# A change to a kernel

A Trainium2 kernel in Tile. Each change is traced through the code before it is run; then its result is given, and at the end why.

## The inputs

From the reference program:

~~~python
D_MODEL = 2048
BATCH = 1
SEQ = 256
DEPTH = 2
HEAD_DIM = 128
N_MIX_HEADS = D_MODEL // HEAD_DIM
N_MIXERS = 4
GROUP_HEADS = N_MIX_HEADS // N_MIXERS
GROUP_W = GROUP_HEADS * HEAD_DIM
MIX_W = N_MIXERS * GROUP_W
BLOCK_Q = 128
ROPE_THETA = 500000.0
FOX_HEADS = GROUP_HEADS
MLA_HEADS = GROUP_HEADS
MLA_Q_RANK = 384
MLA_KV_RANK = 256
MLA_NOPE = 128
MLA_ROPE = 64
MLA_V = 128
SGU_GROUPS = GROUP_HEADS
SGU_CH = HEAD_DIM
SGU_CHUNK = 128
DIFF_HEADS = GROUP_HEADS
DIFF_D = HEAD_DIM // 2
DIFF_ROT = DIFF_D // 4
MEM_LEN = 256
CROSS_HEADS = 4
CROSS_HEAD_DIM = 128
CROSS_W = CROSS_HEADS * CROSS_HEAD_DIM
FFN_HIDDEN = ((8 * D_MODEL // 3 + 255) // 256) * 256
EPS = 1e-6
IN_SIZES = (GROUP_W, GROUP_W, GROUP_W, FOX_HEADS,
            MLA_Q_RANK, MLA_KV_RANK, MLA_ROPE,
            2 * GROUP_W,
            GROUP_W, GROUP_W, GROUP_W)
N_IN = 3 * GROUP_W + FOX_HEADS + MLA_Q_RANK + MLA_KV_RANK + MLA_ROPE + 2 * GROUP_W + 3 * GROUP_W
F32 = jnp.float32
~~~

The reference program's inputs, by name, type and shape:

~~~text
x: float32 [1, 256, 2048]
mem: float32 [1, 256, 2048]
positions: int32 [1, 256]
g_mix: float32 [2, 2048]
w_in: float32 [2, 2048, 4804]
b_f: float32 [2, 4]
g_cq: float32 [2, 384]
g_ckv: float32 [2, 256]
w_uq: float32 [2, 384, 768]
w_ukv: float32 [2, 256, 1024]
sgu_ln_g: float32 [2, 512]
sgu_ln_b: float32 [2, 512]
w_s: float32 [2, 4, 128, 128]
b_s: float32 [2, 4, 128]
lam_q1: float32 [2, 64]
lam_k1: float32 [2, 64]
lam_q2: float32 [2, 64]
lam_k2: float32 [2, 64]
g_diff: float32 [2, 128]
w_o: float32 [2, 2048, 2048]
g_mem: float32 [2048]
g_cross: float32 [2, 2048]
w_cq: float32 [2, 2048, 512]
w_ck: float32 [2, 2048, 512]
w_cv: float32 [2, 2048, 512]
w_co: float32 [2, 512, 2048]
g_ffn: float32 [2, 2048]
w_gate: float32 [2, 2048, 5632]
w_up: float32 [2, 2048, 5632]
w_down: float32 [2, 5632, 2048]
g_final: float32 [2048]
~~~

## The kernel

This version passes the check below. Parts that the changes do not touch are left out, as marked.

~~~python
import math
from collections import deque
from contextlib import ExitStack
import numpy as np
import concourse.bass as bass
import concourse.tile as tile
from concourse import mybir
from concourse.masks import make_identity
F32 = mybir.dt.float32
F32R = mybir.dt.float32r
I32 = mybir.dt.int32
AF = mybir.ActivationFunctionType
ALU = mybir.AluOpType
AX = mybir.AxisListType
PSUM = bass.MemoryType.PSUM
P = 128
T = 2
S = T * P
D = 2048
L = 2
EPS = 1e-6
NC = 4
NEG = -3.0e38
FFN = 5632
NCH = FFN // 512
COLS = dict(
# ... lines 27 to 29 left out
SLOTS = 21
AHEAD = 3
LEAD = 8
O_ORDER = [4, 5, 6, 7, 12, 13, 14, 15, 0, 1, 2, 3, 8, 9, 10, 11]
RAWS = 4
POOLED = ("wco", "wo", "cq", "fk", "fv")
PI_LO = float(np.nextafter(np.float32(np.pi), np.float32(0)))
MAGIC = 1.5 * 2.0 ** 23
def _two_pi_parts():
    def cut(v, bits):
        m, e = math.frexp(v)
        return math.ldexp(math.floor(m * 2 ** bits), e - bits)
    c1 = cut(2 * math.pi, 12)
    c2 = cut(2 * math.pi - c1, 12)
    c3 = float(np.float32(2 * math.pi - c1 - c2))
    return c1, c2, c3
def _freqs():
    f = [500000.0 ** (-i / r) for r in (64, 16) for i in range(0, r, 2)]
    return np.broadcast_to(np.array(f, np.float64).astype(np.float32), (P, 40)).copy()
class Task:
    def __init__(self, gen, deps=()):
        self.gen, self.done, self.deps = gen, False, deps
    def step(self):
        if not self.done:
            try:
                next(self.gen)
            except StopIteration:
                self.done = True
    def drain(self):
        for t in self.deps:
            t.drain()
        while not self.done:
            self.step()
class Until:
    def __init__(self, task, cond):
        self.task, self.cond = task, cond
    def drain(self):
        while not self.cond():
            self.task.step()
class Split:
    def __init__(self, n):
        self.parts, self.tasks, self.lazy = [None] * n, [[] for _ in range(n)], None
        self.late = None
    def prepare(self, k):
        if self.lazy is not None:
            self.lazy[k].drain()
    def need(self, k):
        for t in self.tasks[k // 4]:
            t.drain()
        if self.late is not None and k >= 2:
            self.late.drain()
    def hi(self, k):
        return self.parts[k // 4][0][:, k % 4, :]
    def lo(self, k):
        return self.parts[k // 4][1][:, k % 4, :]
class Group:
    def __init__(self, name, blocks, ncols, xs, turned, done, ks=None, last=False, begin=None, hold=0):
        self.name, self.blocks, self.ncols, self.xs, self.turned, self.done = name, blocks, ncols, xs, turned, done
        self.ks = list(range(sum(k for _, k in blocks))) if ks is None else ks
        self.last, self.begin, self.hold = last, begin, hold
        self.ps = None
class Unit:
    def __init__(self, group, block, k0, n, i):
        self.group, self.block, self.k0, self.n, self.i = group, block, k0, n, i
class Block:
    def __init__(self, src, cols):
        self.src, self.cols, self.raw = src, cols, None
class Kernel:
    def __init__(self, ctx, tc, a, out):
        self.tc, self.nc, self.a, self.out = tc, tc.nc, a, out
        pool = lambda n, b, **k: ctx.enter_context(tc.tile_pool(name=n, bufs=b, **k))
        self.const = pool("const", 1)
        self.xpool = pool("xpool", 1)
        self.raw = pool("raw", RAWS)
        self.whl = pool("whl", 5)
        self.slots = pool("slots", SLOTS)
# ... lines 106 to 111 left out
    def slot(self, name, dtype=F32, shape=(P, 4, 256)):
        return self.slots.tile(list(shape), dtype, tag="slot", name=name)
    def split_tile(self, name):
        return (self.slot(name + "_hi", F32R), self.slot(name + "_lo", F32R))
    def bank(self, name):
        return self.psa.tile([P, 512], F32, tag="att", name=name)
    def tbank(self, name):
        return self.pst.tile([P, 512], F32, tag="tp", name=name)
    def sm(self, name, n, bufs=None):
        return self.small.tile([P, n], F32, tag=f"sm_{name}", name=name, bufs=bufs)
    def soon(self, gen, deps=()):
        t = Task(gen, deps)
        self.urgent.append(t)
        return t
    def later(self, gen):
        def f():
            yield
            yield from gen
        t = Task(f())
        self.background.append(t)
        return t
    @staticmethod
    def wait(*tasks):
        while not all(t.done for t in tasks):
            yield
    def step(self):
        for t in list(self.urgent):
            t.step()
        self.urgent = [t for t in self.urgent if not t.done]
        for t in list(self.background)[:2]:
            t.step()
        self.background = deque(t for t in self.background if not t.done)
    def high(self, src, hi, scale=None):
        if scale is None:
            self.nc.scalar.copy(hi, src)
        else:
            self.nc.scalar.activation(hi, src, AF.Identity, bias=0.0, scale=scale)
    def low(self, src, hi, lo, scale=None, eng=None):
        if scale is None:
            (eng or self.nc.vector).tensor_tensor(out=lo, in0=src, in1=hi.bitcast(F32), op=ALU.subtract)
        else:
            self.nc.vector.scalar_tensor_tensor(out=lo, in0=src, scalar=scale, in1=hi.bitcast(F32), op0=ALU.mult, op1=ALU.subtract)
    def split(self, src, hi, lo, scale=None, eng=None):
        self.high(src, hi, scale)
        self.low(src, hi, lo, scale, eng)
    def split_turned(self, tv, part, j0, gains):
        n = tv.shape[1]
        for i in range(n):
            self.high(tv[:, i, :], part[0][:, j0 + i, :], gains[:, i : i + 1])
        for i in range(n):
            self.low(tv[:, i, :], part[0][:, j0 + i, :], part[1][:, j0 + i, :], gains[:, i : i + 1])
    def drive(self, groups):
        units, held = [], []
        for g in groups:
            i, own = 0, []
            for src, kper in g.blocks:
                b = Block(src, kper * g.ncols)
                step = 1 if not units and not own else 1024 // g.ncols if g.ncols in (256, 512) else 2
                for k0 in range(0, kper, step):
                    n = min(step, kper - k0)
                    own.append(Unit(g, b, k0, n, i))
                    i += n
            if g.hold:
# ... lines 175 to 179 left out
        for i, u in enumerate(units):
            while ready < min(len(units), i + 1 + AHEAD):
                self.convert(units[ready])
                ready += 1
            if u.i == 0 and u.group.begin is not None:
                u.group.begin()
            if u.group.last and u.i >= len(u.group.ks) - LEAD:
                if u.i == len(u.group.ks) - LEAD:
                    for t in range(T):
                        for v in units[i:]:
                            self.multiply_natural(v, [t])
                        u.group.done(u.group.ps, t)
                continue
            if u.group.turned:
# ... lines 194 to 196 left out
            if u.i + u.n == len(u.group.ks):
                u.group.done(u.group.ps)
            self.step()
    def convert(self, u):
        nc, b, nw = self.nc, u.block, u.n * u.group.ncols
        at = self.blocks_.index(b)
        while self.fetched < min(len(self.blocks_), at + RAWS):
            f = self.blocks_[self.fetched]
            f.raw = self.raw.tile([P, 2048], F32, tag="raw", name="raw")
            if self.fetched in self.with_block:
                for i, c in enumerate(range(0, f.cols, nw // u.n)):
                    self.with_block[self.fetched](i)
                    nc.sync.dma_start(f.raw[:, c : c + nw // u.n], f.src[:, c : c + nw // u.n])
            else:
                nc.sync.dma_start(f.raw[:, : f.cols], f.src)
            self.fetched += 1
        for i in range(u.n):
            u.group.xs.prepare(u.group.ks[u.i + i])
        u.hi = self.whl.tile([P, 1024], F32R, tag="whi", name="whi")
        u.lo = self.whl.tile([P, 1024], F32R, tag="wlo", name="wlo")
        self.split(b.raw[:, u.k0 * u.group.ncols : u.k0 * u.group.ncols + nw], u.hi[:, :nw], u.lo[:, :nw], eng=nc.gpsimd if u.group.name in POOLED and u.i % 4 == 0 else None)
    def operands(self, u):
        g = u.group
        if g.ps is None:
            if g.last:
                g.ps = [self.bank(g.name) for _ in range(T)]
            else:
                w = self.psw.tile([P, 2, 512], F32, tag="w", name=g.name)
                g.ps = [w[:, i, :] for i in range(2)]
        for i in range(u.n):
            g.xs.need(g.ks[u.i + i])
            yield u.i + i, g.ks[u.i + i], u.hi[:, i * g.ncols : (i + 1) * g.ncols], u.lo[:, i * g.ncols : (i + 1) * g.ncols]
    def multiply_natural(self, u, ts):
        g, mm = u.group, self.nc.tensor.matmul
        for i, k, wh, wl in self.operands(u):
            for t in ts:
                o = g.ps[t][:, : g.ncols]
                xh, xl = g.xs.hi(k)[:, t * P : (t + 1) * P], g.xs.lo(k)[:, t * P : (t + 1) * P]
                mm(o, xh, wh, start=(i == 0), stop=False)
                mm(o, xh, wl, start=False, stop=False)
                mm(o, xl, wh, start=False, stop=(i == len(g.ks) - 1))
    def multiply_turned(self, u):
        g, mm = u.group, self.nc.tensor.matmul
        nj = g.ncols // P
        for i, k, wh, wl in self.operands(u):
            for j in range(nj):
                o = g.ps[j // 2][:, (j % 2) * S : (j % 2 + 1) * S]
                end = i == len(g.ks) - 1 and (j % 2 == 1 or j == nj - 1)
                h, l = wh[:, j * P : (j + 1) * P], wl[:, j * P : (j + 1) * P]
                mm(o, h, g.xs.hi(k), start=(i == 0 and j % 2 == 0), stop=False)
                mm(o, h, g.xs.lo(k), start=False, stop=False)
                mm(o, l, g.xs.hi(k), start=False, stop=end)
    def blocks(self, name, l, g=None, kper=4):
        ap = self.a[name][l] if g is None else self.a[name][l, g]
        return [(ap[b], kper) for b in range(ap.shape[0])]
    def power(self, dst, src, n):
        self.nc.gpsimd.tensor_tensor(out=dst, in0=src, in1=self.mhalf[:, :n], op=ALU.pow)
    def rms(self, sumsq, n, width, name):
        v = self.sm(name + "v", n)
        self.nc.vector.tensor_scalar(v[:], sumsq, 1.0 / width, EPS, ALU.mult, ALU.add)
        r = self.sm(name, n)
        self.power(r[:], v[:], n)
        return r
    def square_sum(self, src, acc):
        junk = self.work.tile([P, 512], F32, tag="junk", name="junk", bufs=1)
        self.nc.scalar.activation(junk[:, : src.shape[-1]], src, AF.Square, accum_out=acc)
    def new_norm(self, name):
        stats = self.const.tile([P, T * NC], F32, name=name + "st")
        return Split(NC), stats[:].rearrange("p (t c) -> p t c", t=T)
    def norm_chunk(self, st, c, g, name, early):
        nc, xs, stats, xc = self.nc, st[0], st[1], self.x[c]
        part = xs.parts[c] = self.split_tile(name)
        for t in range(T):
            self.square_sum(xc[:, t, :], stats[:, t, c : c + 1])
        st[4] += 1
        yield
        yield
        if early:
            raw = self.slot("xT")
            yield from self.turn_blocks(xc[:], raw)
        for b in range(2):
            tv = raw[:, 2 * b : 2 * b + 2, :] if early else self.turn(xc, 2 * b, 2, "xT")
            self.split_turned(tv, part, 2 * b, self.gains[:, g, 4 * c + 2 * b : 4 * c + 2 * b + 2])
            yield
    def finish_norm(self, stats, name, res):
        ss = self.sm(name + "ss", T)
        self.nc.vector.tensor_reduce(ss[:], stats[:], AX.X, ALU.add)
        res.append(self.rms(ss[:], T, D, name))
        yield
    def spread(self, r, name, rb):
        nc = self.nc
        dg = self.work.tile([P, S], F32, tag="diag", name="diag", bufs=1)
        for t in range(T):
            nc.vector.tensor_scalar(dg[:, t * P : (t + 1) * P], self.ident[:], r[:, t : t + 1], None, ALU.mult)
        yield
        ps = self.bank(name + "ps")
        nc.tensor.matmul(ps[:, :S], self.ones[:], dg[:], start=True, stop=True)
        nc.scalar.copy(rb[:], ps[:, :S])
    @staticmethod
    def twice(ap):
        return ap.unsqueeze(1).to_broadcast([P, 2, S])
# ... lines 298 to 310 left out
    def times(self, r, scale):
        if scale is None:
            return r
        rs = self.sm("rs", T)
        self.nc.vector.tensor_scalar(rs[:], r[:], scale, None, ALU.mult)
        return rs
    def out_natural(self, ps, lo, n, dst, r=None):
        nc = self.nc
        for t in range(T):
            o, i = dst[:, t, :], ps[t][:, lo : lo + n]
            if r is None:
                nc.scalar.copy(o, i)
            else:
                nc.scalar.mul(o, i, r[:, t : t + 1])
    def turn(self, nat, j0, n, name):
        tp = self.tbank(name)
        for j in range(n):
            for t in range(T):
                self.nc.tensor.transpose(tp[:, j * S + t * P : j * S + (t + 1) * P], nat[:, t, (j0 + j) * P : (j0 + j + 1) * P], self.ident[:])
        return tp[:].rearrange("p (j s) -> p j s", j=2)[:, :n, :]
    def turn_blocks(self, nat, dst, n=4):
        src = nat.rearrange("p t (c b i) -> p t c b i", c=4, b=4)
        for i in range(16):
            a, b = i % 4, i // 4
            o = dst[32 * b : 32 * b + 32].rearrange("p c (t a j) -> p t c a j", t=T, a=4)
            self.nc.vector.transpose(o[:, :, :, a, :], src[32 * a : 32 * a + 32, :, :, b, :])
            if i % n == n - 1:
                yield
    def scores(self, pairs, name="s"):
        ps = self.bank(name)
        first = True
        for q, off, nk in ((1, 0, S), (0, S, P)):
            for n, (x, y) in enumerate(pairs):
                if x.dtype == F32R:
                    nk = S
                self.nc.tensor.matmul(ps[:, off : off + nk], x[:, q * P : (q + 1) * P], y[:, :nk], start=first, stop=(q == 0 and n == len(pairs) - 1))
                first = False
        return ps
    def soft(self, ps, name):
        nc = self.nc
        p = self.work.tile([P, 512], F32, tag="p", name=name + "p", bufs=6)
# ... lines 352 to 362 left out
    def inverse(self, sums):
        inv = self.sm("inv", 2, bufs=4)
        self.nc.vector.reciprocal(inv[:], sums[:])
        return inv
    def normalise(self, p, inv):
        for i, (off, nk) in enumerate(((0, S), (S, P))):
            self.nc.vector.tensor_scalar(p[:, off : off + nk], p[:, off : off + nk], inv[:, i : i + 1], None, ALU.mult)
    def turn_p(self, p, name):
        nc = self.nc
        ps = self.tbank(name)
        nc.tensor.transpose(ps[:, 0:P], p[:, S : S + P], self.ident[:])
        nc.tensor.transpose(ps[:, P : 2 * P], p[:, 0:P], self.ident[:])
        nc.tensor.transpose(ps[:, 2 * P : 3 * P], p[:, P : 2 * P], self.ident[:])
        pt = self.work.tile([P, 384], F32, tag="pt", name=name + "t", bufs=3)
        nc.scalar.copy(pt[:], ps[:, :384])
        return pt
    def attend(self, h, pairs, v, y, name):
# ... lines 380 to 388 left out
        o = self.bank(name + "o")
        nc.tensor.matmul(o[:, 0:S], v[:, 0, h * P : (h + 1) * P], pt[:, 0:S], start=True, stop=False)
        nc.tensor.matmul(o[:, P:S], v[:, 1, h * P : (h + 1) * P], pt[:, S : S + P], start=False, stop=True)
        self.split(o[:, :S], y[0][:, h, :], y[1][:, h, :])
    def attend_diff(self, h, l, dq, dk, dv, on, ss):
        nc = self.nc
        maps = [self.bank("d%ds" % (i + 1)) for i in range(2)]
        for q, off, nk in ((1, 0, S), (0, S, P)):
            for i, ps in enumerate(maps):
                r = slice(64 * i, 64 * i + 64)
                nc.tensor.matmul(ps[:, off : off + nk], dq[r, h, q * P : (q + 1) * P], dk[r, h, :nk], start=(q == 1), stop=(q == 0))
        (p1, s1), (p2, s2) = [self.soft(ps, "d%d" % (i + 1)) for i, ps in enumerate(maps)]
        yield
        yield
        self.normalise(p1, self.inverse(s1))
        c2 = self.sm("c2", 2)
        nc.vector.tensor_scalar(c2[:], self.inverse(s2)[:], self.neglam[:, l : l + 1], None, ALU.mult)
        for i, (off, nk) in enumerate(((0, S), (S, P))):
            nc.vector.scalar_tensor_tensor(out=p1[:, off : off + nk], in0=p2[:, off : off + nk], scalar=c2[:, i : i + 1], in1=p1[:, off : off + nk], op0=ALU.mult, op1=ALU.add)
        yield
        yield
        yield
        pt = self.turn_p(p1, "dpt")
        yield
        yield
        o = self.bank("do")
        hs = slice(h * P, (h + 1) * P)
        nc.tensor.matmul(o[:, 0:P], pt[:, 0:P], dv[:, 0, hs], start=True, stop=False)
        nc.tensor.matmul(o[:, P:S], pt[:, P:S], dv[:, 0, hs], start=False, stop=False)
        nc.tensor.matmul(o[:, P:S], pt[:, S : S + P], dv[:, 1, hs], start=False, stop=True)
        nc.vector.tensor_copy(on[:, :, hs], o[:, :S].rearrange("p (t d) -> p t d", t=T))
        yield
        for t in range(T):
            self.square_sum(on[:, t, hs], ss[:, 4 * t + h : 4 * t + h + 1])
    def finish_diff(self, l, heads, on, ss, y):
        nc = self.nc
        for t in heads:
            t.drain()
        lam_init = 0.8 - 0.6 * math.exp(-0.3 * l)
        rd = self.rms(ss[:], 8, P, "drms")
        nc.gpsimd.tensor_scalar(rd[:], rd[:], 1.0 - lam_init, None, ALU.mult)
        for t in range(T):
            ov = on[:, t, :].rearrange("p (h d) -> p h d", h=4)
            nc.gpsimd.tensor_tensor(out=ov, in0=ov, in1=rd[:, 4 * t : 4 * t + 4].unsqueeze(2).to_broadcast([P, 4, P]), op=ALU.mult)
        yield
        yield
        raw = self.slot("ydT")
        yield from self.turn_blocks(on[:], raw)
        for b in range(2):
            self.split(raw[:, 2 * b : 2 * b + 2, :], y[0][:, 2 * b : 2 * b + 2, :], y[1][:, 2 * b : 2 * b + 2, :], self.gsm[:, l, 5:6])
            yield
    def rope(self, x, heads, width, half, cos, sin):
        eng = self.nc.gpsimd
        xv = x.rearrange("p t (h w) -> p t h w", h=heads)
        tmp = self.slot("rope", shape=(P, 4, T, heads, half))
        x1, x2 = xv[:, :, :, 0:half], xv[:, :, :, half : 2 * half]
        c = cos.unsqueeze(2).to_broadcast([P, T, heads, half])
        s = sin.unsqueeze(2).to_broadcast([P, T, heads, half])
        m = [tmp[:, i] for i in range(4)]
        eng.tensor_tensor(out=m[0], in0=x1, in1=c, op=ALU.mult)
        eng.tensor_tensor(out=m[1], in0=x2, in1=s, op=ALU.mult)
        eng.tensor_tensor(out=m[2], in0=x1, in1=s, op=ALU.mult)
        eng.tensor_tensor(out=m[3], in0=x2, in1=c, op=ALU.mult)
        eng.tensor_tensor(out=x1, in0=m[0], in1=m[1], op=ALU.subtract)
        eng.tensor_tensor(out=x2, in0=m[2], in1=m[3], op=ALU.add)
    def constants(self):
        nc, a, c = self.nc, self.a, self.const
        self.gains = c.tile([P, 7, 16], F32, name="gains")
        nc.scalar.dma_start(self.gains[:], a["gains"])
        self.warm = c.tile([P, 1], F32, name="warm")
        self.ones = c.tile([P, P], F32, name="ones")
        nc.vector.memset(self.ones[:], 1.0)
        self.ident = c.tile([P, P], F32, name="ident")
        make_identity(nc, self.ident[:])
        self.mhalf = c.tile([P, 8], F32, name="mhalf")
        nc.vector.memset(self.mhalf[:], -0.5)
        nc.scalar.copy(self.warm[:], self.ones[:, 0:1])
    def constants_mix(self):
        nc, a, c = self.nc, self.a, self.const
        self.gsm = c.tile([P, L, 6], F32, name="gsm")
        nc.gpsimd.dma_start(self.gsm[:], a["gsm"])
        self.bf = c.tile([P, L * 4], F32, name="bf")
        nc.gpsimd.dma_start(self.bf[:], a["bf"].partition_broadcast(P))
        posi = c.tile([P, T], I32, name="posi")
        nc.gpsimd.dma_start(posi[:], a["pos"])
        fr = c.tile([P, 40], F32, name="fr")
        nc.gpsimd.dma_start(fr[:], a["freqs"])
        lq = self.work.tile([1, L, 4, 64], F32, tag="lq", name="lq", bufs=1)
        nc.gpsimd.dma_start(lq[:].rearrange("p l i d -> p (l i d)"), a["lam"])
        self.mask = c.tile([P, S], F32, name="mask")
        nc.gpsimd.memset(self.mask[:], 0.0)
        nc.gpsimd.affine_select(out=self.mask[:, P:], in_=self.mask[:, P:], compare_op=ALU.is_ge, fill=NEG, base=0, pattern=[[-1, P]], channel_multiplier=1)
        self.upper = c.tile([P, 3 * P], F32, name="upper")
        nc.gpsimd.memset(self.upper[:, 0:P], 0.0)
        nc.gpsimd.memset(self.upper[:, P:], 1.0)
        nc.gpsimd.affine_select(out=self.upper[:, P : 2 * P], in_=self.upper[:, P : 2 * P], compare_op=ALU.is_ge, fill=0.0, base=0, pattern=[[1, P]], channel_multiplier=-1)
        for _ in range(8):
            yield
        self.pick = c.tile([P, 6], F32, name="pick")
        for i in range(4):
            nc.vector.tensor_reduce(self.pick[:, i : i + 1], self.ident[:].rearrange("p (h i) -> p h i", h=4)[:, :, i], AX.X, ALU.add)
        for i in range(2):
            nc.vector.tensor_tensor(out=self.pick[:, 4 + i : 5 + i], in0=self.pick[:, 2 * i : 2 * i + 1], in1=self.pick[:, 2 * i + 1 : 2 * i + 2], op=ALU.add)
        dots = c.tile([1, L, 2], F32, name="dots")
        lj = c.tile([1, 64], F32, name="lj")
        for l in range(L):
            for i in range(2):
                nc.vector.tensor_tensor_reduce(out=lj[:], in0=lq[:, l, 2 * i, :], in1=lq[:, l, 2 * i + 1, :], scale=1.0, scalar=0.0, op0=ALU.mult, op1=ALU.add, accum_out=dots[:, l, i : i + 1])
        ex = c.tile([1, L, 2], F32, name="ex")
        nc.scalar.activation(ex[:], dots[:], AF.Exp)
        yield
        nl = c.tile([1, L], F32, name="nl")
        for l in range(L):
            lam_init = 0.8 - 0.6 * math.exp(-0.3 * l)
            nc.vector.scalar_tensor_tensor(out=nl[:, l : l + 1], in0=ex[:, l, 1:2], scalar=lam_init, in1=ex[:, l, 0:1], op0=ALU.subtract, op1=ALU.subtract)
        yield
        yield
        ps = self.bank("lam")
        nc.tensor.matmul(ps[:, :L], self.ones[0:1, :], nl[:], start=True, stop=True)
        self.neglam = c.tile([P, L], F32, name="neglam")
        nc.scalar.copy(self.neglam[:], ps[:, :L])
        pos = c.tile([P, T], F32, name="pos")
        nc.vector.tensor_copy(pos[:], posi[:])
        ang = c.tile([P, T, 40], F32, name="ang")
        for t in range(T):
            nc.vector.tensor_scalar(ang[:, t, :], fr[:], pos[:, t : t + 1], None, ALU.mult)
        kk = c.tile([P, T, 40], F32, name="kk")
        c1, c2, c3 = _two_pi_parts()
        for f in (2.0 ** 20, 2.0 ** 10, 1.0):
            nc.vector.tensor_scalar(kk[:], ang[:], 1.0 / (2 * math.pi * f), MAGIC, ALU.mult, ALU.add)
            nc.vector.tensor_scalar(kk[:], kk[:], MAGIC, None, ALU.subtract)
            for cc in (c1, c2, c3):
                nc.vector.scalar_tensor_tensor(out=ang[:], in0=kk[:], scalar=-cc * f, in1=ang[:], op0=ALU.mult, op1=ALU.add)
            yield
        nc.vector.tensor_scalar(ang[:], ang[:], PI_LO, -PI_LO, ALU.min, ALU.max)
        self.sin = c.tile([P, T, 40], F32, name="sin")
        self.cos = c.tile([P, T, 40], F32, name="cos")
        nc.vector.scalar_tensor_tensor(out=kk[:], in0=ang[:], scalar=-1.0, in1=ang[:], op0=ALU.mult, op1=ALU.min)
# ... lines 527 to 531 left out
    def latent(self, nat, w, nk, off, l, name, xs):
        nc = self.nc
        ss = self.sm(name + "ss", T)
        for t in range(T):
            self.square_sum(nat[:, t, :], ss[:, t : t + 1])
        rc = self.rms(ss[:], T, w, name + "r")
        for _ in range(3):
# ... lines 539 to 549 left out
    def gates(self, z, rows):
        nc = self.nc
        for _ in range(3):
# ... lines 553 to 559 left out
        lf2 = self.work.tile([P, T, 4, 32], F32, tag="lf2", name="lf2", bufs=1)
# ... lines 561 to 573 left out
        for t in range(T):
            nc.tensor.matmul(cp[:, :S], lf2[:, t].rearrange("p h i -> p (h i)"), self.upper[:, P - t * P : 3 * P - t * P], start=(t == 0), stop=(t == 1))
        part = self.slot("cum", F32R, shape=(P, 2, S))
        self.split(cp[:, :S], part[:, 0, :], part[:, 1, :])
# ... lines 578 to 584 left out
    def diff_operand(self, nat, dst, n):
        self.rope(nat, 8, 64, 8, self.cos[:, :, 32:40], self.sin[:, :, 32:40])
        yield
        yield
        yield from self.turn_blocks(nat, dst, n)
    def mla_rotary(self, qr, qrT, kr, krT):
        nc = self.nc
# ... lines 592 to 603 left out
    def gate_weights(self, l, wsT, bs, lnw):
        nc, a = self.nc, self.a
        nc.gpsimd.dma_start(wsT[:], a["w_sT"][l])
        nc.gpsimd.dma_start(bs[:], a["b_s"][l])
        nc.gpsimd.dma_start(lnw[:].rearrange("p i d -> p (i d)"), a["ln"][l].partition_broadcast(P))
        yield
        yield
        nc.gpsimd.affine_select(out=wsT[:], in_=wsT[:], compare_op=ALU.is_ge, fill=0.0, base=0, pattern=[[0, 4], [1, P]], channel_multiplier=-1)
    def gate_norm(self, v, lnw):
        nc = self.nc
        for t in range(T):
# ... lines 615 to 619 left out
            nc.vector.tensor_scalar(ve[:], mv[:, 1:2], EPS, None, ALU.add)
            rs = self.sm("lnr", 1)
            self.power(rs[:], ve[:], 1)
            yield
            nc.vector.tensor_scalar(v[:, t, :], v[:, t, :], mv[:, 0:1], rs[:], ALU.subtract, ALU.mult)
            nc.gpsimd.tensor_tensor(out=v[:, t, :], in0=v[:, t, :], in1=lnw[:, 0, :], op=ALU.mult)
            nc.gpsimd.tensor_tensor(out=v[:, t, :], in0=v[:, t, :], in1=lnw[:, 1, :], op=ALU.add)
            yield
    def gate_mix(self, u, v, wsT, bs, y):
        nc = self.nc
        for t in range(T):
            mx = self.bank("mx")
            for g in range(4):
                hs = slice(g * P, (g + 1) * P)
                nc.tensor.matmul(mx[:, hs], wsT[:, g, :], v[:, t, hs], start=(g == 0), stop=(g == 3))
            for g in range(4):
                hs = slice(g * P, (g + 1) * P)
                nc.vector.scalar_tensor_tensor(out=u[:, t, hs], in0=mx[:, hs], scalar=bs[:, g : g + 1], in1=u[:, t, hs], op0=ALU.add, op1=ALU.mult)
        yield
        raw = self.slot("ysT")
        yield from self.turn_blocks(u[:], raw)
        for b in range(2):
            self.split(raw[:, 2 * b : 2 * b + 2, :], y[0][:, 2 * b : 2 * b + 2, :], y[1][:, 2 * b : 2 * b + 2, :])
            yield
    def mixers(self, l, norm, st, mem):
        y = Split(4)
        s = {}
        hT, rr = norm[0], norm[2]
        cqT, ckvT = Split(1), Split(1)
        def out_dq(ps):
            yield from self.wait(norm[3], self.ready)
            done_turned("dq", 64.0 ** -0.5, self.diff_operand)(ps)
        def done_dq(ps):
            s["dq0"] = self.soon(out_dq(ps), [norm[3], self.ready])
        def done_m1(ps):
            s["dq0"].drain()
            r = rr[0]
            z = self.sm("fz", 8, bufs=1)
            for t in range(T):
                self.nc.vector.scalar_tensor_tensor(out=z[:, 4 * t : 4 * t + 4], in0=ps[t][:, 0:4], scalar=r[:, t : t + 1], in1=self.bf[:, 4 * l : 4 * l + 4], op0=ALU.mult, op1=ALU.add)
            nat = self.slot("cq", shape=(P, T, 384))
            self.out_natural(ps, 4, 384, nat, r)
            cqT.parts[0] = self.split_tile("cqT")
            cqT.tasks[0] = [self.soon(self.latent(nat, 384, 3, 0, l, "cq", cqT))]
            s["rows"] = self.slot("rows", F32R, shape=(P, 2, S))
            s["gates"] = self.soon(self.gates(z, s["rows"]))
        def done_m2(ps):
            r = rr[0]
            krs = self.slot("kr", shape=(P, 2, 2, S))
            s["kr"], s["krT"] = krs[:, 0, :, :P], krs[:, 1, 0, :]
            self.out_natural(ps, 256, 64, s["kr"][:, :, 0:64], r)
            nat = self.slot("ckv", shape=(P, T, 256))
            self.out_natural(ps, 0, 256, nat, r)
            ckvT.parts[0] = self.split_tile("ckvT")
            ckvT.tasks[0] = [self.soon(self.latent(nat, 256, 2, 3, l, "ckv", ckvT))]
        def done_turned(name, scale, turn):
            def f(ps):
                nat = self.slot(name, shape=(P, T, 512))
                self.out_natural(ps, 0, 512, nat, self.times(rr[0], scale))
                s[name] = self.slot(name + "T")
                s["t" + name] = self.soon(turn(nat[:], s[name], 2))
            return f
        def done_latent(name, scale=None):
            def f(ps):
                s[name] = self.slot(name)
                t = s["t" + name] = self.soon(self.out_turned(ps, s[name], None, scale))
                t.drain()
            return f
        def done_uqr(ps):
            s["qr"] = self.slot("qr", shape=(P, T, 256))
            for t in range(T):
                self.nc.scalar.mul(s["qr"][:, t, :], ps[t][:, :256], 192.0 ** -0.5)
            s["qrT"] = self.slot("qrT", shape=(P, 2, S))
            s["rot"] = self.soon(self.mla_rotary(s["qr"], s["qrT"], s["kr"], s["krT"]))
        def done_uv(ps):
            s["lv"] = self.slot("lv", shape=(P, T, 512))
            self.out_natural(ps, 0, 512, s["lv"])
            y.parts[1] = self.split_tile("ym")
            def head(h):
                yield from self.wait(s["rot"], s["tuqn"], s["tukn"])
                yield
                b = (h % 2) * 64
                pairs = [(s["uqn"][:, h, :], s["ukn"][:, h, :]), (s["qrT"][b : b + 64, h // 2, :], s["krT"][b : b + 64, :])]
                yield from self.attend(h, pairs, s["lv"], y.parts[1], "m")
            y.tasks[1] = [self.later(head(h)) for h in range(4)]
        def done_dv(ps):
            dv = self.slot("dv", shape=(P, T, 512))
            self.out_natural(ps, 0, 512, dv, rr[0])
            def all_heads():
                on = self.slot("on", shape=(P, T, 512))
                ss = self.sm("dss", 8, bufs=1)
                yield from self.wait(s["tdq"], s["tdk"])
                heads = [Task(self.attend_diff(h, l, s["dq"], s["dk"], dv, on, ss)) for h in range(4)]
                i = 0
                while not heads[-1].done:
                    for t in heads[: i // 3 + 1]:
                        t.step()
                    i += 1
                    yield
                y.parts[3] = self.split_tile("yd")
                yield from self.finish_diff(l, heads, on, ss, y.parts[3])
            y.tasks[3] = [self.later(all_heads())]
        def done_fv(ps):
            fv = self.slot("fv", shape=(P, T, 512))
            self.out_natural(ps, 0, 512, fv, rr[0])
            y.parts[0] = self.split_tile("yf")
            def head(h):
                yield from self.wait(s["gates"], s["tfq"], s["tfk"])
                yield
                rows = s["rows"][32 * h : 32 * h + 4]
                yield from self.attend(h, [(rows[:, 1, :], rows[:, 0, :]), (s["fq"][:, h, :], s["fk"][:, h, :])], fv, y.parts[0], "f")
            y.tasks[0] = [self.later(head(h)) for h in range(4)]
        def done_v(ps):
            v = s["v"] = self.slot("v", shape=(P, T, 512))
            s["ws"] = self.slot("wsT", shape=(P, 4, P))
            s["bs"] = self.sm("bs", 4, bufs=1)
            lnw = self.slot("lnw", shape=(P, 2, 512))
            s["gw"] = self.soon(self.gate_weights(l, s["ws"], s["bs"], lnw))
            for t in range(T):
                self.nc.scalar.activation(v[:, t, :], ps[t], AF.Gelu_apprx_tanh, bias=0.0, scale=rr[0][:, t : t + 1])
            s["gn"] = self.soon(self.gate_norm(v, lnw))
        def done_u(ps):
            u = self.slot("u", shape=(P, T, 512))
            y.parts[2] = self.split_tile("ys")
            for t in range(T):
                self.nc.scalar.activation(u[:, t, :], ps[t], AF.Gelu_apprx_tanh, bias=0.0, scale=rr[0][:, t : t + 1])
            def mix():
                s["gw"].drain()
                s["gn"].drain()
                yield from self.gate_mix(u, s["v"], s["ws"], s["bs"], y.parts[2])
            y.tasks[2] = [self.soon(mix())]
        def group(name, turned, done):
            return Group(name, self.blocks("w_" + name, l), COLS[name][1] - COLS[name][0], hT, turned, done)
        def up(name, xs, kper, ncols, turned, done):
            return Group(name, self.blocks("w_" + name, l, kper=kper), ncols, xs, turned, done)
        yield group("dq", False, done_dq)
        yield group("m1", False, done_m1)
# ... lines 757 to 767 left out
        yield group("u", False, done_u)
        for c in range(NC):
            yield Group("wo", self.blocks("w_o", l, c), 512, y, False, self.into_x(c, st, 1 + 3 * l, "cT", c < NC - 1), O_ORDER, begin=mem if c == NC - 1 else None, hold=0 if c else 4)
    def into_x(self, c, st=None, g=None, name=None, early=False):
        def f(ps):
            for t in range(T):
                x = self.x[c][:, t, :]
                self.nc.vector.tensor_tensor(out=x, in0=ps[t][:], in1=x, op=ALU.add)
            if st is not None:
                st[0].tasks[c] = [self.soon(self.norm_chunk(st, c, g, name, early))]
                if c == NC - 1:
                    self.norm_after(st)
        return f
    def norm_after(self, st):
        chunks = [t for c in st[0].tasks for t in c]
        def f():
            while st[4] < NC:
                yield
            yield
            yield from self.finish_norm(st[1], "rn", st[2])
        st[3] = self.soon(f(), chunks)
    def norm(self, name):
        xs, stats = self.new_norm(name)
        return [xs, stats, [], None, 0]
    def take(self, m, xs, k, g):
        part, j = xs.parts[k // 4], k % 4
        self.split(m[:, j, :], part[0][:, j, :], part[1][:, j, :], self.gains[:, g, k : k + 1])
    def squares(self, m, c, acc):
        nc = self.nc
        nc.scalar.square(m[:], m[:])
        yield
        add = lambda o, a, b: nc.gpsimd.tensor_tensor(out=o, in0=a, in1=b, op=ALU.add)
        add(m[:, 0:2, :], m[:, 0:2, :], m[:, 2:4, :])
        add(acc[:] if c == 0 else m[:, 0, :], m[:, 0, :], m[:, 1, :])
        if c:
            add(acc[:], acc[:], m[:, 0, :])
    def from_squares(self, acc, res, r):
        ps = self.bank("ss")
        for t in range(T):
            self.nc.tensor.matmul(ps[:, t : t + 1], acc[:, t * P : (t + 1) * P], self.ones[:, 0:1], start=(t == 0), stop=(t == T - 1))
        v = self.sm("ssv", T)
        self.nc.vector.tensor_scalar(v[:], ps[:, 0:T], 1.0 / D, EPS, ALU.mult, ALU.add)
        self.power(r[:], v[:], T)
        res.append(r)
        yield
    def memory(self, xs, acc):
        def fetch(c):
            m = self.slot("memT")
            self.nc.gpsimd.dma_start(m[:].rearrange("p j s -> p (j s)"), self.a["memT"][c])
            return m
        xs.taken = 0
        m = fetch(0)
        yield
        for c in range(NC):
            nxt = fetch(c + 1) if c + 1 < NC else None
            xs.parts[c] = self.split_tile("memTs")
            for j in range(4):
# ... lines 825 to 827 left out
            xs.taken += 1
            if acc is not None:
                yield from self.squares(m, c, acc)
            m = nxt
            yield
    def memory_rms(self, acc, taken, res):
        while not taken.done:
            yield
        yield
        yield from self.from_squares(acc, res, self.const.tile([P, T], F32, name="memr"))
        rb = self.const.tile([P, S], F32, name="memrb")
        yield from self.spread(res[0], "memr", rb)
        res.append(rb)
    def start_memory(self, l, memT, mres):
        def f():
            acc = self.const.tile([P, S], F32, name="macc") if l == 0 else None
            t = self.soon(self.memory(memT, acc))
            for c in range(NC):
                memT.tasks[c] = [Until(t, lambda c=c: memT.taken > c)]
            if l == 0:
                memT.rms = self.soon(self.memory_rms(acc, t, mres), [t])
        return f
    def attend_memory(self, before, q, kT, h, p_out):
        nc = self.nc
        yield from self.wait(*before)
        if h < 2:
            yield
        ps = self.bank("cs")
        for t in range(T):
            nc.tensor.matmul(ps[:, t * S : (t + 1) * S], q[:, h, t * P : (t + 1) * P], kT[:, h, :], start=(t == 0), stop=(t == 1))
        nm = self.sm("nm", 2, bufs=4)
        nc.vector.tensor_reduce(nm[:], ps[:].rearrange("p (t k) -> p t k", t=T), AX.X, ALU.max, negate=True)
        p = self.work.tile([P, 512], F32, tag="p", name="cp", bufs=6)
# ... lines 861 to 867 left out
        yield
        tp = self.tbank("cpt")
        for kt in range(2):
            for t in range(T):
                nc.tensor.transpose(tp[:, kt * S + t * P : kt * S + (t + 1) * P], p[:, t * S + kt * P : t * S + (kt + 1) * P], self.ident[:])
        nc.scalar.copy(p_out, tp[:])
    def cross(self, l, norm, st, memT, mres):
        s = {}
        y, cT = Split(1), norm[0]
        def out_q(ps):
            nat = self.slot("cq", shape=(P, T, 512))
            self.out_natural(ps, 0, 512, nat, self.times(norm[2][0], 128.0 ** -0.5))
            s["q"] = self.slot("cqT")
            yield
            yield from self.turn_blocks(nat[:], s["q"])
        def done_q(ps):
            norm[3].drain()
            s["tq"] = self.soon(out_q(ps))
        def done_k(ps):
            if l == 0:
                memT.rms.drain()
            kT = self.slot("ckT")
            s["tk"] = self.soon(self.out_turned(ps, kT, mres[1]))
            s["p"] = [self.slot("cpT", shape=(P, 2, 512)) for _ in range(2)]
            s["heads"] = [self.later(self.attend_memory((s["tq"], s["tk"]), s["q"], kT, h, s["p"][h // 2][:, h % 2, :])) for h in range(4)]
        def out_v(ps, hh):
# ... lines 894 to 902 left out
            for i in range(2):
                h = 2 * hh + i
                for kt in range(2):
                    self.nc.tensor.matmul(o[:, i * S : (i + 1) * S], v[:, kt, h * P : (h + 1) * P], s["p"][hh][:, i, kt * S : (kt + 1) * S], start=(i == 0 and kt == 0), stop=(i == 1 and kt == 1))
            ov = o[:].rearrange("p (i s) -> p i s", i=2)
            self.split(ov, y.parts[0][0][:, 2 * hh : 2 * hh + 2, :], y.parts[0][1][:, 2 * hh : 2 * hh + 2, :])
        def done_v(hh):
            def f(ps):
                s["tv%d" % hh] = self.soon(out_v(ps, hh))
                if hh == 1:
                    y.tasks[0] = [s["tv0"]]
                    y.late = s["tv1"]
            return f
        yield Group("cq", self.blocks("w_cq", l), 512, cT, False, done_q)
        yield Group("ck", self.blocks("w_ck", l), 512, memT, True, done_k)
        for hh in range(2):
            yield Group("cv", self.blocks("w_cv", l, hh, 8), 256, memT, False, done_v(hh))
        for c in range(NC):
            yield Group("wco", self.blocks("w_co", l, c), 512, y, False, self.into_x(c, st, 2 + 3 * l, "fT"), hold=0 if c else 1)
    def ffn(self, l, norm, st):
        nc, a, fT = self.nc, self.a, norm[0]
        s = {}
        def done_gate(ps):
            norm[3].drain()
            r = norm[2][0]
            s["g"] = self.slot("silu", shape=(P, T, 512))
            for t in range(T):
                nc.scalar.activation(s["g"][:, t, :], ps[t], AF.Silu, bias=0.0, scale=r[:, t : t + 1])
        def out_up(ps, g, part):
            r = norm[2][0]
            for t in range(T):
                nc.vector.scalar_tensor_tensor(out=g[:, t, :], in0=ps[t], scalar=r[:, t : t + 1], in1=g[:, t, :], op0=ALU.mult, op1=ALU.mult)
            yield
            raw = self.slot("hidT")
            yield from self.turn_blocks(g, raw)
            for b in range(2):
                self.split(raw[:, 2 * b : 2 * b + 2, :], part[0][:, 2 * b : 2 * b + 2, :], part[1][:, 2 * b : 2 * b + 2, :])
                yield
        def done_up(hid, j):
            def f(ps):
                hid.parts[j] = self.split_tile("hid")
                hid.tasks[j] = [self.soon(out_up(ps, s["g"], hid.parts[j]))]
            return f
        for j0, j1 in ((0, 6), (6, NCH)):
            hid = Split(j1 - j0)
            for j in range(j0, j1):
                yield Group("gate", self.blocks("w_gate", l, j), 512, fT, False, done_gate)
                yield Group("up", self.blocks("w_up", l, j), 512, fT, False, done_up(hid, j - j0))
            for c in range(NC):
                w = [(a["w_down"][l, c, b], 4) for b in range(j0, j1)]
                if j1 < NCH:
                    done = self.into_x(c)
                elif l + 1 < L:
                    done = self.into_x(c, st, 3 * (l + 1), "hT", c < NC - 1)
                else:
                    done = self.final(c, st[1])
                yield Group("down", w, 512, hid, False, done, last=(l == L - 1 and j1 == NCH and c == NC - 1))
    def final(self, c, stats):
        nc = self.nc
        def add(ps, t):
            x = self.x[c][:, t, :]
            nc.vector.tensor_tensor(out=x, in0=ps[t][:], in1=x, op=ALU.add)
            self.square_sum(x, stats[:, t, c : c + 1])
            return x, self.gf[c // 2][:, (c % 2) * 512 : (c % 2 + 1) * 512]
        def whole(ps):
            if c == 0:
                self.gf = [self.slot("gf", shape=(P, 1024)) for _ in range(2)]
                for i in range(2):
                    nc.gpsimd.dma_start(self.gf[i][:], self.a["g_final"][:, i * 1024 : (i + 1) * 1024].partition_broadcast(P))
            for t in range(T):
                x, g = add(ps, t)
                nc.gpsimd.tensor_tensor(out=x, in0=x, in1=g, op=ALU.mult)
        def finish(ps, t):
            xc, g = add(ps, t)
            ss = self.sm("rfinss", 1)
            nc.vector.tensor_reduce(ss[:], stats[:, t, :], AX.X, ALU.add)
            r = self.rms(ss[:], 1, D, "rfin")
            for i in (0, 1, 2, 3):
                x = self.x[i][:, t, :]
                if i == 1 or (i == 0 and t == 0):
                    nc.scalar.mul(x, x, r[:])
                elif i == 2 and t == 0:
                    nc.gpsimd.tensor_scalar(x, x, r[:], None, ALU.mult)
                elif i == 3:
                    nc.vector.scalar_tensor_tensor(out=x, in0=x, scalar=r[:], in1=g, op0=ALU.mult, op1=ALU.mult)
                else:
                    nc.vector.tensor_scalar(x, x, r[:], None, ALU.mult)
                nc.sync.dma_start(self.out[t * P : (t + 1) * P, i * 512 : (i + 1) * 512], x)
        return finish if c == NC - 1 else whole
    def run(self):
        nc, a = self.nc, self.a
        self.constants()
        self.x = [self.xpool.tile([P, T, 512], F32, name=f"x{c}") for c in range(NC)]
        norm = self.norm("n0")
        hT, res = norm[0], norm[2]
        acc = self.const.tile([P, S], F32, name="xacc")
        xT = [self.slot("xT") for _ in range(NC)]
        def fetch(c):
            def f(i):
                nc.sync.dma_start(xT[c][:, i, :], a["xT"][c, :, i * S : (i + 1) * S])
            return f
        def first(k):
            if k % 4 == 0:
                hT.parts[k // 4] = self.split_tile("hT")
            self.take(xT[k // 4], hT, k, 0)
            yield
        def setup():
            for c in range(NC):
                while not hT.lazy[4 * c + 3].done:
                    yield
                yield from self.squares(xT[c], c, acc)
                nc.sync.dma_start(self.x[c][:], a["x"][:, c * 512 : (c + 1) * 512].rearrange("(t p) d -> p t d", p=P))
            yield
            yield
            yield
            yield from self.from_squares(acc, res, self.const.tile([P, T], F32, name="xr"))
        self.with_block = {c: fetch(c) for c in range(NC)}
        hT.lazy = [Task(first(k)) for k in range(4 * NC)]
        norm[3] = self.soon(setup(), hT.lazy)
        self.ready = self.soon(self.constants_mix())
        groups, mres = [], []
        for l in range(L):
            after = self.norm("n1")
            memT = Split(NC)
            groups += self.mixers(l, norm, after, self.start_memory(l, memT, mres))
            norm, after = after, self.norm("n2")
            groups += self.cross(l, norm, after, memT, mres)
            norm, after = after, self.norm("n0")
            groups += self.ffn(l, norm, after)
            norm = after
        self.drive(groups)
def _pack(w, kper=4):
    lead, (k, n) = w.shape[:-2], w.shape[-2:]
    w = w.reshape(lead + (k // (P * kper), kper, P, n))
    w = np.swapaxes(w, -3, -2)
    return np.ascontiguousarray(w.reshape(lead + (k // (P * kper), P, kper * n)))
def _groups(w, width=512):
    l, k, n = w.shape
    return w.reshape(l, k, n // width, width).transpose(0, 2, 1, 3)
def _ktiles(w, order):
    l, g, k, n = w.shape
    return w.reshape(l, g, k // P, P, n)[:, :, order].reshape(l, g, k, n)
def _layout(i):
    f = {k: np.asarray(v) for k, v in i.items()}
    a = {}
    for name, (lo, hi) in COLS.items():
        a["w_" + name] = _pack(f["w_in"][:, :, lo:hi])
    uq = f["w_uq"].reshape(L, 384, 4, 192)
    a["w_uqn"] = _pack(uq[..., :128].reshape(L, 384, 512), 3)
    a["w_uqr"] = _pack(uq[..., 128:].reshape(L, 384, 256), 3)
    uk = f["w_ukv"].reshape(L, 256, 4, 256)
    a["w_ukn"] = _pack(uk[..., :128].reshape(L, 256, 512), 2)
    a["w_uv"] = _pack(uk[..., 128:].reshape(L, 256, 512), 2)
    a["w_o"] = _pack(_ktiles(_groups(f["w_o"]), O_ORDER))
    a["w_cq"] = _pack(f["w_cq"])
    a["w_ck"] = _pack(f["w_ck"])
    a["w_cv"] = _pack(_groups(f["w_cv"], 256), 8)
    a["w_co"] = _pack(_groups(f["w_co"]))
    a["w_gate"] = _pack(_groups(f["w_gate"]))
    a["w_up"] = _pack(_groups(f["w_up"]))
    a["w_down"] = _pack(_groups(f["w_down"]))
    a["x"] = f["x"].reshape(S, D)
    for name, key in (("xT", "x"), ("memT", "mem")):
        a[name] = f[key].reshape(S, NC, 4, P).transpose(1, 3, 2, 0).reshape(NC, P, 4 * S)
    a["pos"] = np.ascontiguousarray(f["positions"].reshape(T, P).T)
    a["freqs"] = _freqs()
    g = np.stack([f["g_mix"][0], f["g_cross"][0], f["g_ffn"][0], f["g_mix"][1], f["g_cross"][1], f["g_ffn"][1], f["g_mem"]])
    a["gains"] = np.ascontiguousarray(g.reshape(7, 16, P).transpose(2, 0, 1))
    gs = np.concatenate([f["g_cq"].reshape(L, 3, P), f["g_ckv"].reshape(L, 2, P), f["g_diff"].reshape(L, 1, P)], 1)
    a["gsm"] = np.ascontiguousarray(gs.transpose(2, 0, 1))
    a["bf"] = f["b_f"].reshape(1, L * 4)
    a["lam"] = np.ascontiguousarray(np.stack([f["lam_q1"], f["lam_k1"], f["lam_q2"], f["lam_k2"]], 1).reshape(1, L * 256))
    a["w_sT"] = np.ascontiguousarray(f["w_s"].transpose(0, 3, 1, 2))
    a["b_s"] = np.ascontiguousarray(f["b_s"].transpose(0, 2, 1))
    a["ln"] = np.ascontiguousarray(np.stack([f["sgu_ln_g"], f["sgu_ln_b"]], 1).reshape(L, 1, 1024))
    a["g_final"] = f["g_final"].reshape(1, D)
    return {k: np.ascontiguousarray(v) for k, v in a.items()}
def _build(arrays):
    import concourse.bacc as bacc
    nc = bacc.Bacc("TRN2", target_bir_lowering=False, num_devices=1)
    aps = {n: nc.dram_tensor(f"in_{n}", v.shape, mybir.dt.from_np(v.dtype), kind="ExternalInput").ap() for n, v in arrays.items()}
    out = nc.dram_tensor("out_0", (S, D), F32, kind="ExternalOutput").ap()
    with tile.TileContext(nc) as tc:
        with ExitStack() as ctx:
            ctx.enter_context(tc.manual_schedule())
            Kernel(ctx, tc, aps, out).run()
    return nc
def kernel(**inputs):
    from concourse.bass_utils import run_bass_kernel_spmd
    arrays = _layout(inputs)
    nc = _build(arrays)
    r = run_bass_kernel_spmd(nc, [{f"in_{n}": v for n, v in arrays.items()}], core_ids=[0])
    return r.results[0]["out_0"].reshape(1, S, D)
~~~

## The check

Each version is built for the chip and then run in the instruction-level simulator with its race detector on. The run must end, and the outputs must be finite and agree with the reference within bounds. A version can fail by a data race, a semaphore race, a deadlock, NaN or inf, wrong values, a read of memory that it has not written, or a refusal by the build. The simulator fills memory that was never written with NaN and refuses most reads of bytes that still belong to an earlier tile. Tile gives a tile its slot at its first write; tiles of one tag take their slots in the order in which the code first writes them, while other ready work may be reordered; a deadlock over slots is found when the kernel is built. The race detector takes semaphore waits and drains, with what follows from them, as order. Queue order serves between TensorE's matmuls and transposes, except in the row-tile case below; on another engine it does not order a compute instruction's write after an earlier compute instruction's read, whatever the distance. It also counts as data races, when nothing orders them, two engines on one PSUM bank and 32-partition quadrant, reads included; two matmuls from different row tiles of one tiling mode into one bank and quadrant; and two Pool instructions in which different Q7 cores both read or both write the same 16 partitions, the cores being counted from each operand's start partition. A wait on an engine's compute instruction covers its earlier compute instructions. Most reads of SBUF or PSUM bytes last written under another tensor's name are refused, padding included.

## Change 1, to the kernel above

~~~diff
--- before.py
+++ after.py
@@ -451,8 +451,9 @@
         eng.tensor_tensor(out=m[3], in0=x2, in1=c, op=ALU.mult)
         eng.tensor_tensor(out=x1, in0=m[0], in1=m[1], op=ALU.subtract)
         eng.tensor_tensor(out=x2, in0=m[2], in1=m[3], op=ALU.add)
-    def constants(self):
+    def constants(self, first):
         nc, a, c = self.nc, self.a, self.const
+        nc.scalar.dma_start(first, a["xT"][0, :, 0:S])
         self.gains = c.tile([P, 7, 16], F32, name="gains")
         nc.scalar.dma_start(self.gains[:], a["gains"])
         self.warm = c.tile([P, 1], F32, name="warm")
@@ -463,6 +464,9 @@
         self.mhalf = c.tile([P, 8], F32, name="mhalf")
         nc.vector.memset(self.mhalf[:], -0.5)
         nc.scalar.copy(self.warm[:], self.ones[:, 0:1])
+        idle = self.tbank("idle")
+        for i in range(7):
+            nc.tensor.matmul(idle[:, :P], self.ones[:], self.ones[:], start=(i == 0), stop=(i == 6))
     def constants_mix(self):
         nc, a, c = self.nc, self.a, self.const
         self.gsm = c.tile([P, L, 6], F32, name="gsm")
@@ -991,15 +995,16 @@
         return finish if c == NC - 1 else whole
     def run(self):
         nc, a = self.nc, self.a
-        self.constants()
+        xT = [self.slot("xT") for _ in range(NC)]
+        self.constants(xT[0][:, 0, :])
         self.x = [self.xpool.tile([P, T, 512], F32, name=f"x{c}") for c in range(NC)]
-        norm = self.norm("n0")
+        norm = self.norm("nx")
+        stats = norm[1]
         hT, res = norm[0], norm[2]
-        acc = self.const.tile([P, S], F32, name="xacc")
-        xT = [self.slot("xT") for _ in range(NC)]
         def fetch(c):
             def f(i):
-                nc.sync.dma_start(xT[c][:, i, :], a["xT"][c, :, i * S : (i + 1) * S])
+                if c or i:
+                    nc.sync.dma_start(xT[c][:, i, :], a["xT"][c, :, i * S : (i + 1) * S])
             return f
         def first(k):
             if k % 4 == 0:
@@ -1007,15 +1012,21 @@
             self.take(xT[k // 4], hT, k, 0)
             yield
         def setup():
+            while not hT.lazy[-1].done:
+                yield
             for c in range(NC):
-                while not hT.lazy[4 * c + 3].done:
-                    yield
-                yield from self.squares(xT[c], c, acc)
                 nc.sync.dma_start(self.x[c][:], a["x"][:, c * 512 : (c + 1) * 512].rearrange("(t p) d -> p t d", p=P))
-            yield
-            yield
-            yield
-            yield from self.from_squares(acc, res, self.const.tile([P, T], F32, name="xr"))
+            for _ in range(3):
+                yield
+            for c in range(NC):
+                for t in range(T):
+                    self.square_sum(self.x[c][:, t, :], stats[:, t, c : c + 1])
+                yield
+            rs = []
+            yield from self.finish_norm(stats, "rn", rs)
+            r = self.const.tile([P, T], F32, name="xr")
+            nc.vector.tensor_copy(r[:], rs[0][:])
+            res.append(r)
         self.with_block = {c: fetch(c) for c in range(NC)}
         hT.lazy = [Task(first(k)) for k in range(4 * NC)]
         norm[3] = self.soon(setup(), hT.lazy)
~~~

### Trace

1. The diff, hunk by hunk.
- Hunk 1: `constants` takes `first`; a new DMA on the ScalarE queue loads `a["xT"][0, :, 0:S]` into `xT[0][:, 0, :]`, tag "slot".
- Hunk 2: a new PSUM tile `idle` from `tbank` (pool `pst`, tag "tp"); seven fp32 matmuls `ones` by `ones` into `idle[:, :P]`.
- Hunk 3: `xT` tiles are created before `constants`; the first norm is named "nx" instead of "n0"; `stats = norm[1]` is now used; `xacc` is gone; `fetch` skips c = 0, i = 0.
- Hunk 4: `setup` waits for `hT.lazy[-1]`, loads `self.x[c]`, runs `square_sum` into `stats`, calls `finish_norm`, and copies the result to const tile "xr". The calls of `squares` and `from_squares` on `xT` are removed.

2. Coverage of `xT[0]`. `_layout` gives `a["xT"]` the shape (4, 128, 1024), so `[0, :, 0:256]` is [128, 256] fp32. The destination `xT[0][:, 0, :]` of the (128, 4, 256) slot is [128, 256]. Same dtype, no cast, so the ScalarE queue may issue it, as it does for `gains`. In `convert`, block 0 runs `for i, c in enumerate(range(0, f.cols, nw // u.n))`. With kper 4 this gives i = 0..3. The test `if c or i` is false only for (0, 0). Pairs (0,1), (0,2), (0,3), (1,0) through (3,3) are still issued. All 16 slices have exactly one writer. `take(xT[0], hT, 0, 0)` reads `m[:, 0, :]` on the same tile object, so Tile draws the read-after-write wait on the new DMA.

3. Slot order. `xT[0]` is now first written at the very start; it was also the first "slot" tile written before, by `fetch(0)(0)`. The first `convert` has at = 0 and fetches while `fetched < 0 + RAWS` = 4, so `xT[0..3]` are written before `split_tile("hT")`. The order of first writes is unchanged. With `squares` removed, the last reader of `xT[c]` is `take` for k = 4c+3, so the four slots are released earlier. Pressure on the 21 slots falls.

4. The `idle` group. `ones` is written by `nc.vector.memset(self.ones[:], 1.0)` before the matmuls. Operands: lhsT [128, 128], rhs [128, 128], output `idle[:, :128]`, 512 bytes in one bank. i = 0 has start, i = 6 has stop, so the group is opened and closed; the value is 7 × 128 = 896, finite. `spread` uses the same operand form, fp32 `self.ones[:]` into a PSUM bank. Can the unread tile hold its "tp" slot for ever? A release depends on all accessors, here the seven matmuls, which wait only on the memset. The slot frees after i = 6. The later users of "tp" (`turn`, `turn_p`, `attend_memory`) are TensorE transposes, behind the idle matmuls in queue order, full-array, not row tiles. Each reader reads only columns its own transposes wrote: `turn_p` writes 0:384 and reads `ps[:, :384]`; `turn` with n = 2 writes and reads 0:512. No byte left under the name "idle" is read in the printed lines. The pool lines of `__init__` are left out, so the bufs of `pst` are not known; the tag and shape are existing ones, so PSUM use does not grow.

5. The name "nxst". In the old code the first `n0st` tile was never written, since `setup` used `xacc`. The loop creates `self.norm("n0")` again per layer, in a pool of one buffer. The new code writes the first stats under "nxst", distinct from "n0st", "n1st", "n2st". No slot is shared with them. Size [128, 8] fp32, against the removed `xacc` of 1 KiB per partition: const space shrinks.

6. When `setup` advances. Group "dq" has ks 0..15; `convert` calls `xs.prepare(k)`, draining `lazy[k]` AHEAD = 3 units early. Block 0 has step 1 (units 0..3); if ncols is 512, blocks 1..3 have step 2 (units 4..9). `COLS` is left out. Unit 9 is converted at i = 6, so the step after i = 6 sees `lazy[-1].done`, issues four DMAs and takes yield 1. Steps 7 and 8 take yields 2 and 3. At i = 9 `done_dq` queues `out_dq`, and the step runs c = 0. Then c = 1, 2, 3 and `finish_norm` follow during "m1". `prepare` runs in increasing k, so `lazy[15]` done means all 16 are done.

7. Is `rr[0]` read before `res.append(r)`? `out_dq` begins with `yield from self.wait(norm[3], self.ready)`. `norm[3].done` is set only at StopIteration, after `res.append(r)`. `done_m1` calls `s["dq0"].drain()`, which drains deps `[norm[3], self.ready]` first; `norm[3].drain()` drains `hT.lazy`, so the `while` loop in `setup` ends. Then `r = rr[0]` exists. `finish_norm` appends to the local `rs`, so `res[0]` is "xr". No index error, no endless Python loop.

8. Does the later finish hold PSUM too long? The "dq" accumulator (tag "w") is evacuated in `out_dq` at the latest inside `done_m1`, before any third group's matmuls are written. That bound held before too. The instructions it waits on include the x DMAs, ScalarE squares, a VectorE reduce and a Pool power; none of these needs a "w" slot. No cycle forms.

9. Writers of `stats`. The view is [128, T = 2, NC = 4]. Trips: (c 0, t 0) writes element 0, (0, 1) element 4, (2, 1) element 6, (3, 1) element 7. All eight are written by `accum_out`, each after the DMA into `self.x[c]`, which is written earlier in the code. `src.shape[-1]` = 512 fits `junk[:, :512]`. Each call takes a new `junk` tile with bufs=1, so it waits for the release of the one before. `tensor_reduce(ss, stats[:], AX.X, add)` gives [128, 2] after all eight are written.

10. Values. `self.x[c][p, t, :]` holds row t·128+p, columns 512c..512c+511. The sum over c is the sum of squares over D = 2048, and `rms` forms (ss/2048 + EPS)^-0.5. The old `from_squares` gave the same quantity in layout [p, t]. `self.x` is first modified in `into_x` at "wo", much later, and Tile orders that write after these reads.

11. Small tags. "sm_rnss", "sm_rnv", "sm_rn" gain one earlier use at the same width T. The `rn` tile is read once by `tensor_copy(r[:], rs[0][:])` and released, before `norm_after` asks for the next. The copy is VectorE, SBUF to SBUF, 2 elements, after the Pool power by the tile dependency.

12. Removed waits. `squares` wrote `xT[c]` in place after the `take` reads; reuse of those slots now waits on the release, which covers the `take` reads on both engines. The x DMAs now sit together on the sync queue, into fresh `xpool` tiles with no slot wait, so weight fetches behind them are only delayed.

13. Weighing. No fault was reached on the printed lines; parts of `drive`, `__init__` and `COLS` are left out. The riskiest new access is the unread `idle` bank handed to later "tp" tiles, closed by `stop=(i == 6)` and TensorE queue order with the slot release. Next is the stats read, closed by the distinct name in `self.norm("nx")` and the eight `square_sum` writes. The forecast is a pass.

Verdict before the run: it passes the check (chance of passing: 86 in 100).

### Result

The version passed the check.

## Why change 1 passed

A near version deadlocked:

~~~text
DeadlockException: Deadlock detected!
Tile raw_8626 (needed by I-8627, InstDMACopy from kernel.py::211) is waiting for a slot of tag 'raw' (without tag= or offset=, a tile's tag is its name) of pool 'raw' (bufs=4); all of that tag's slots are held by raw_8473, raw_8513, raw_8549, raw_8583.
Tile n0st_120 (needed by I-8606, InstActivation from kernel.py::262) is waiting for a slot of tag 'n0st' (without tag= or offset=, a tile's tag is its name) of pool 'const' (bufs=1); all of that tag's slots are held by n0st_123.
If the tiles on a line above must be live at the same time, raise bufs= for their tag or give some of them another tag.
  line 1103, in kernel: nc = _build(arrays)
[cut]
~~~

From that version to this one:

~~~diff
--- before.py
+++ after.py
@@ -999,5 +999,6 @@
         self.constants(xT[0][:, 0, :])
         self.x = [self.xpool.tile([P, T, 512], F32, name=f"x{c}") for c in range(NC)]
-        norm = self.norm("n0")
+        norm = self.norm("nx")
+        stats = norm[1]
         hT, res = norm[0], norm[2]
         def fetch(c):
@@ -1020,8 +1021,8 @@
             for c in range(NC):
                 for t in range(T):
-                    self.square_sum(self.x[c][:, t, :], norm[1][:, t, c : c + 1])
+                    self.square_sum(self.x[c][:, t, :], stats[:, t, c : c + 1])
                 yield
             rs = []
-            yield from self.finish_norm(norm[1], "rn", rs)
+            yield from self.finish_norm(stats, "rn", rs)
             r = self.const.tile([P, T], F32, name="xr")
             nc.vector.tensor_copy(r[:], rs[0][:])
~~~

The easiest place to break was the new use of the first norm's statistics tile inside `setup`. `setup` is a generator: `run` creates it before `for l in range(L)`, but its body executes during `self.drive(groups)`. By then `run` has rebound `norm`, so a `norm[1]` inside `setup` means the last norm of the loop, layer 1's `self.norm("n0")`. This rule comes from the code. The line `stats = norm[1]` binds the tile at once, and `self.norm("nx")` gives it a tag that no other tile uses.

The near version had neither line. The message states that an untagged tile's tag is its name, and that `n0st` in pool `const` has bufs=1. Its early `square_sum` wrote the last norm's tile, likely `n0st_123`, which took the single slot. That tile is accessed again in `final`, at the kernel's end. `n0st_120`, likely layer 0's, is needed by `norm_chunk` before layer 1 can start, so the two wait on each other. The `raw` line likely follows from that stall.

The kernel before the change also had three tiles named `n0st`. The first was never written, because `setup` used `xacc`, and the other two were live one after the other. The binding without the rename: not run.

On a chip. No chip run of this version is shown, and a pass in the simulator leaves that open.

The trace in hindsight. Step 5 came closest: it closed the slot clash by the distinct name "nxst". It did not see that the loop rebinds `norm` before `setup` executes, so the closing role of `stats = norm[1]` went unnamed; step 1 only lists the line, and step 13 credits the rename and the eight `square_sum` writes.



Steps 4, 6 and 8 rested on left-out lines (`pst` and `psw` bufs, `COLS`, `drive`); the pass settles those doubts for the simulator.

To carry over. When a change makes a deferred generator write a tile it reaches through a variable, check what that variable names when the body executes, not when it is defined. Then check that no other tile of the same name in a bufs=1 pool must be live at the same time.
